# A change to a kernel

A Trainium2 kernel in Tile. Each change is traced through the code before it is run; then its result is given, and at the end why.

## The inputs

From the reference program:

~~~python
D_MODEL = 1024
BATCH = 1
SEQ = 2048
DEPTH = 1
DEC_BATCH = 8
DEC_SEQ = 4
PAST_LEN = 8192
PAGE_SIZE = 128
HEAD_DIM = 64
N_ATT_HEADS = 8
ATT_WIDTH = N_ATT_HEADS * HEAD_DIM
ATT_SCALE = HEAD_DIM ** -0.5
DILATED_GROUPS = ((128, 1), (512, 4), (2048, 16))
WINDOW_MAX = 2048
BAND_BLOCK = 128
ROPE_THETA = 10000.0
N_RET_HEADS = 4
RET_QK_DIM = 64
RET_V_DIM = 128
RET_QK_WIDTH = N_RET_HEADS * RET_QK_DIM
RET_V_WIDTH = N_RET_HEADS * RET_V_DIM
RET_CHUNK = 128
MIX_WIDTH = RET_V_WIDTH + ATT_WIDTH
IN_WIDTHS = (RET_QK_WIDTH, RET_QK_WIDTH, RET_V_WIDTH, RET_V_WIDTH, ATT_WIDTH, ATT_WIDTH, ATT_WIDTH)
IN_WIDTH = 2 * RET_QK_WIDTH + 2 * RET_V_WIDTH + 3 * ATT_WIDTH
D_FF = -(-8 * D_MODEL // (3 * 256)) * 256
N_MOD = 6
EPS = 1e-6
kernel_name = 'hymba_retention_dilated_attn_step'
_drawn_inputs = setup_inputs
def setup_inputs(seed: int = 0) -> dict:
    key = jax.random.key(seed)
    ks = jax.random.split(key, 18)
    buf = min(WINDOW_MAX, PAST_LEN)
    def nrm(k, shape, scale):
        return jax.random.normal(k, shape, jnp.float32) * scale
    return {
        'x_prompt': nrm(ks[0], (BATCH, SEQ, D_MODEL), 1.0),
        'x_sample': nrm(ks[1], (DEC_BATCH, DEC_SEQ, D_MODEL), 1.0),
        'cache_attn_k': nrm(ks[2], (DEPTH, DEC_BATCH, buf, N_ATT_HEADS, HEAD_DIM), 1.0),
        'cache_attn_v': nrm(ks[3], (DEPTH, DEC_BATCH, buf, N_ATT_HEADS, HEAD_DIM), 1.0),
        'state_ret': nrm(ks[4], (DEPTH, DEC_BATCH, N_RET_HEADS, RET_QK_DIM, RET_V_DIM), 1.0),
        'c_prompt': nrm(ks[5], (BATCH, D_MODEL), 1.0),
        'c_sample': nrm(ks[6], (DEC_BATCH, D_MODEL), 1.0),
        'w_ada': nrm(ks[7], (DEPTH, D_MODEL, N_MOD * D_MODEL), 0.5 * D_MODEL ** -0.5),
        'b_ada': nrm(ks[8], (DEPTH, N_MOD * D_MODEL), 0.02),
        'norm1_g': 1.0 + nrm(ks[9], (DEPTH, D_MODEL), 0.02),
        'w_in': nrm(ks[10], (DEPTH, D_MODEL, IN_WIDTH), D_MODEL ** -0.5),
        'w_out': nrm(ks[11], (DEPTH, MIX_WIDTH, D_MODEL), MIX_WIDTH ** -0.5),
        'norm2_g': 1.0 + nrm(ks[12], (DEPTH, D_MODEL), 0.02),
        'w_gate': nrm(ks[13], (DEPTH, D_MODEL, D_FF), D_MODEL ** -0.5),
        'w_up': nrm(ks[14], (DEPTH, D_MODEL, D_FF), D_MODEL ** -0.5),
        'w_down': nrm(ks[15], (DEPTH, D_FF, D_MODEL), D_FF ** -0.5),
        'final_g': 1.0 + nrm(ks[16], (D_MODEL,), 0.02),
    }
def setup_inputs(seed=0):
    import zlib
    import numpy as np
    out = dict(_drawn_inputs(seed))
    spreads = {}
    factors = {'cache_attn_k': 2.982, 'norm2_g': 8.0, 'final_g': 2.853}
    for name, (base, spread) in spreads.items():
        noise = np.random.default_rng([zlib.crc32(name.encode()), seed]).standard_normal(out[name].shape)
        drawn = base * np.exp(spread * noise) if base else spread * noise
        out[name] = jnp.asarray(drawn.astype(out[name].dtype))
    for name, factor in factors.items():
        out[name] = (out[name] * factor).astype(out[name].dtype)
    return out
~~~

## The kernel

This version passes the check below. Parts that the changes do not touch are left out, as marked.

~~~python
from contextlib import ExitStack
import concourse.bass as bass
import concourse.tile as tile
from concourse import mybir
from concourse._compat import with_exitstack
F32 = mybir.dt.float32
F32R = mybir.dt.float32r
AF = mybir.ActivationFunctionType
ALU = mybir.AluOpType
PSUM = bass.MemoryType.PSUM
DRAM = bass.MemoryType.DRAM
T, DM, NS, NB, NT4 = 2048, 1024, 32, 8, 4
HD, NAH, NRH, RV = 64, 8, 4, 128
DFF, NFF = 2816, 22
EPS = 1e-6
# ... lines 16 to 84 left out
def hybrid_step(ctx: ExitStack, tc: tile.TileContext, i: dict, o: dict):
    nc = tc.nc
    pe, act, dve, pool, sp = nc.tensor, nc.scalar, nc.vector, nc.gpsimd, nc.sync
    def f32(ap):
        return ap.bitcast(F32)
    def rr(ap):
        return ap.bitcast(F32R)
    def dma(dst, src, q=None):
# ... lines 93 to 106 left out
        def pools(name, bufs, space=None):
# ... lines 108 to 145 left out
    def rotate(dst, src, tab, kind, tmp_pool, np_, name):
        t1 = tmp_pool.tile([np_, 512], F32, tag="rt1", name="rt1")
        t2 = tmp_pool.tile([np_, 512], F32, tag="rt2", name="rt2")
# ... lines 149 to 176 left out
    def phase_in(after):
# ... lines 178 to 206 left out
        xts, xns, s3s = {}, {}, {}
# ... lines 208 to 246 left out
                    t = wraw.tile([128, 512], F32, tag="raw", name="raw")
# ... lines 248 to 294 left out
        B = {}
# ... lines 296 to 309 left out
        def rest_mm(x):
            n, q = divmod(x, 4)
            hi, lo = B.pop(("s", x))
            if q == 0:
                B["p"] = psz.tile([128, 512], F32, tag="z", name="adaps")
# ... lines 315 to 338 left out
        def sumsq(x, key, np_):
            s3 = s3s[key] = sm.tile([128, 3], F32, tag="s3", name="s3")[0:np_]
# ... lines 341 to 383 left out
        def xs_b():
# ... lines 385 to 391 left out
            for b in range(NB):
# ... lines 393 to 395 left out
                dve.tensor_tensor(tv[:, :, b], tv[:, :, b], b_, ALU.add)
            tf = t[:, 0:2, :].rearrange("p a n -> p (a n)").rearrange("p (k n) -> p k n", k=8)
            act.copy(hsT[:, :, 0:32], tf)
            dve.tensor_tensor(hsT[:, :, 32:64], tf, f32(hsT[:, :, 0:32]), ALU.subtract)
        def qk_out(t, which, z):
# ... lines 401 to 403 left out
            pool.tensor_tensor(lo, z, f32(hi), ALU.subtract)
# ... lines 405 to 421 left out
        def gemm(t, j, part=None, between=None):
# ... lines 423 to 428 left out
            elif t in EARLY:
# ... lines 430 to 440 left out
        def evac(t, c, ps):
# ... lines 442 to 449 left out
            elif c == 1:
# ... lines 451 to 453 left out
            elif c == 2:
# ... lines 455 to 457 left out
            elif c in (3, 4):
# ... lines 459 to 463 left out
            else:
# ... lines 465 to 470 left out
                pool.tensor_tensor(v[:, :, 0:64], zv, f32(v[:, :, 64:128]), ALU.subtract)
# ... lines 472 to 478 left out
        def sample_chunk(c, j):
# ... lines 480 to 485 left out
            s = zp.tile([128, 512], F32, tag="z", name="zs")[0:NS]
            act.copy(s, ps[32:64, :])
            dve.tensor_tensor(s, ps[0:32, :], s, ALU.add)
            if c in (0, 3, 4):
                rotate(s, s, rots[:, 1 if c else 0].rearrange("p (o a) v d -> p o a v d", o=1), max(0, c - 2), rp, NS, "s")
            elif c == 2:
# ... lines 492 to 519 left out
        at = {
            2: [(load_x, 1)],
            3: [(wl,)],
            4: [(norm_a, 0), (wl,), (load_bada, AO[3])],
            5: [(wl,)],
            6: [(norm_x, 0)],
# ... lines 526 to 533 left out
        for x in range(18):
# ... lines 535 to 540 left out
            n, q = divmod(x - 4 - ML, 4)
# ... lines 542 to 545 left out
            n, q = divmod(x - 3 - ML, 4)
            if 0 <= n < 4 and q == 0:
                ada_sum(n)
            for f, *a in at.get(x, ()):
# ... lines 550 to 570 left out
        for j, (hf, c) in enumerate(jobs):
            final = j == len(jobs) - 1
            late = j >= len(jobs) - 2
            if final:
                close_weights()
            elif late:
                close_early()
            for s in range(8):
                t = hf * 8 + s
                if late:
                    next(after)
# ... lines 582 to 585 left out
                m = {(0, 0): s + 2, (0, 4): s, (0, 5): s + 8}.get((hf, c))
                end = 8 if c == 0 else 16
                first = hf == 0 and c == 0
# ... lines 589 to 596 left out
                if first and s == 5:
                    load_xs()
                    sumsq(XS["x"], "s", NS)
# ... lines 600 to 609 left out
                if late:
                    next(after)
                if hf == 0 and 1 <= j <= 4:
# ... lines 613 to 618 left out
                elif j == 0 and s == 7:
# ... lines 620 to 632 left out
            if hf == 0:
# ... lines 634 to 637 left out
    def attention(after):
# ... lines 639 to 682 left out
        def row_max(h, gi):
# ... lines 684 to 687 left out
            for step, t0, prev, _, _, mc in groups[gi]:
# ... lines 689 to 698 left out
            for s, n, mc, off in todo:
                dve.tensor_tensor_reduce(out=junk[:, off - n:off], in0=s, in1=mask[:, 256 - n:256], scale=1.0, scalar=-3.0e38,
                                         op0=ALU.add, op1=ALU.max, accum_out=d["m"][:, mc:mc + 1])
# ... lines 702 to 716 left out
        def stats2(h):
# ... lines 718 to 723 left out
            dve.scalar_tensor_tensor(n[:, 1], r[:, 0], -1.0, f32(n[:, 0]), ALU.mult, ALU.subtract)
# ... lines 725 to 729 left out
        def weights(h, gi):
# ... lines 731 to 740 left out
            for x, (step, t0, _, nxt, kt, _) in enumerate(groups[gi]):
# ... lines 742 to 758 left out
            (dve if gi in DV[h] else pool).tensor_tensor(lo[:, 0:off], p[:, 0:off], f32(hi[:, 0:off]), ALU.subtract)
            return h, gi, hi, lo
        ACC = {}
        def values(h, gi, hi, lo):
# ... lines 763 to 770 left out
            for j, (step, t0, _, nxt, kt, _) in enumerate(groups[gi]):
                n = 256 if nxt else 128
                for e in range(n // 128):
                    q0 = t0 + 128 * step * e
                    cs = slice(off + 128 * e, off + 128 * e + 128)
                    if step == 16:
                        todo.append(("d", slice(128 * j, 128 * j + 128), step, kt, cs))
                    else:
                        todo.append((q0 // 512, q0 % 512 // (128 if step == 1 else 1), step, kt, cs))
                off += n
            for x, (b, oc, step, kt, cs) in enumerate(todo):
# ... lines 782 to 789 left out
                if step == 16:
                    o_ = ACC[b][:, oc]
                elif step == 4:
                    o_ = ACC[b][:, 128 * oc:128 * oc + 128]
                else:
                    o_ = ACC[b].rearrange("p (r w i) -> p w r i", r=4, w=4)[:, oc]
                ph, pl = hi[:, cs], lo[:, cs]
# ... lines 797 to 804 left out
            elif (gi - 4) % 4 == 3:
                s = slice(512 * bank, 512 * bank + 512)
                y = d["y"][:, s].rearrange("p (i r) -> p r i", r=4)
                dve.tensor_tensor(y, ACC.pop(bank)[0:66].rearrange("p (r i) -> p r i", r=4), y, ALU.add)
# ... lines 809 to 841 left out
        def ones(t):
            for x, v in ((3, 1.0), (2, 0.0)):
                dve.tensor_scalar(t[x][64:66], zero[64:66, 0:1].to_broadcast([2, T]), v, None, ALU.add)
# ... lines 845 to 862 left out
        def early(h):
            for x in range(10):
                row_max(h, 2 * x)
                row_max(h, 2 * x + 1)
                yield
            for f in (stats1, stats1w, None, stats1r, None, stats2, stats2w, None, stats2r):
                if f:
                    f(h)
                yield
        WAIT = 7
        C1 = 25
        for _ in range(WAIT):
            yield
        calls = WAIT
        for _ in early(0):
# ... lines 878 to 881 left out
            yield
        ahead = early(1)
        while calls < 32:
            calls += 1
            if calls >= C1:
                next(ahead)
            yield
# ... lines 889 to 903 left out
        for t in [v16] + v1s + v4s:
            pool.tensor_scalar(t[:, :, 128:130], zero[:, 0:32].rearrange("p (b d) -> p b d", d=2), 1.0, None, ALU.add)
# ... lines 906 to 913 left out
        for n in range(last + 8):
            tick()
            h, s = divmod(n, NG)
# ... lines 917 to 920 left out
            next(ahead, None)
# ... lines 922 to 949 left out
            if n == NAH * NG - 1:
                while closes:
                    closes.pop()()
                close_right()
                next(after)
            if n == last:
                close_left()
            if n >= NAH * NG:
                next(after)
        settle()
        close_low()
    def mixing(after, R):
# ... lines 962 to 975 left out
        S = {}
        def r0_(c):
            if c < 16:
                z = zin.tile([128, 1280], F32, tag="z", name="rz")
                kT = qkp.tile([128, 2, 128], F32, tag="kT", name="rkT")
                cs = slice(c * 128, c * 128 + 128)
                for e in range(2):
                    dma(qpad[c % 5][64 * e:64 * e + 64, e::2], d_rT[0:256, cs].rearrange("(k e d) n -> e d k n", e=2, d=64)[e])
                dma(kT, d_rT[256:512, cs].rearrange("(k p) n -> p k n", p=128))
                dma(z, d_r[cs, :])
# ... lines 986 to 998 left out
        def r3(c):
# ... lines 1000 to 1006 left out
            up = pR.tile([128, 2, 256], F32, tag="r", name="rup")
            for pr in range(2):
                pe.matmul(up[:, pr], d["kz"][:, pr * 128:(pr + 1) * 128], z[:, 256 + pr * 256:512 + pr * 256], start=(pr == 0),
# ... lines 1010 to 1014 left out
            pool.tensor_tensor(st4[:, 1], st4[:, 0], epx, ALU.add)
            pool.tensor_tensor(st4[:, 2], st4[:, 1], nhalf, ALU.pow)
            for h in range(4):
                pr, off = h // 2, 64 * (h % 2)
                r = rs[off:off + 64, pr, :]
                u = up[off:off + 64, pr, off * 2:off * 2 + 128]
                if c:
                    dve.scalar_tensor_tensor(r, r, _gpow(h, 128), u, ALU.mult, ALU.add)
# ... lines 1023 to 1035 left out
        def sa1():
# ... lines 1037 to 1043 left out
            for e in range(2):
                ps = slice(64 * e, 64 * e + 64)
                src = pt[ps, 0:128].rearrange("p (k b t) -> p k b t", k=4, t=4)
                hi, lo = (qb[ps].rearrange("p (k x) -> p k x", k=4)[:, :, 0:512].rearrange("p k (b y) -> p k b y", y=64)
                          [:, :, :, 32 * a + 4 * e:32 * a + 4 * e + 4] for a in range(2))
                act.copy(hi, src)
                todo.append((lo, src, hi))
            for lo, src, hi in todo:
                dve.tensor_tensor(lo, src, f32(hi), ALU.subtract)
# ... lines 1053 to 1084 left out
        def sr5():
# ... lines 1086 to 1089 left out
            pool.tensor_scalar(st4s[:, 1], st4s[:, 0], 1.0 / RV, EPS, ALU.mult, ALU.add)
# ... lines 1091 to 1098 left out
        def sr6():
# ... lines 1100 to 1104 left out
            dve.tensor_tensor(mixs[:, 0:4, 32:64], v, f32(mixs[:, 0:4, 0:32]), ALU.subtract)
# ... lines 1106 to 1110 left out
        def su(b):
# ... lines 1112 to 1116 left out
            for h in range(4):
                pr, off = h // 2, 64 * (h % 2)
                r = st0[off:off + 64, b, pr, :]
                dve.scalar_tensor_tensor(r, r, _gpow(h, 4), pu[off:off + 64, pr * 256 + 2 * off:pr * 256 + 2 * off + 128], ALU.mult,
                                         ALU.add)
# ... lines 1122 to 1124 left out
        raw, KT, VH, B = {}, {}, {}, {}
        def load_kv(which, x, t=None):
            if not 0 <= x < NP:
                return
            b, n = divmod(x, 7)
            if t is None:
                t = kvp.tile([128, 512], F32, tag=which, name=f"s{which}")
            raw[which, x] = t
# ... lines 1133 to 1137 left out
            if which == "v" and n == 0:
                vn = raw["n", b] = sw1.tile([4, 512], F32, tag="vn", name="vn")
                dma(vn, d_zs[4 * b:4 * b + 4, 2560:3072])
        def k_T(x):
            k = raw.pop(("k", x))
# ... lines 1143 to 1149 left out
            dve.tensor_tensor(kl, v, f32(kh), ALU.subtract)
            KT[x] = (kh, kl)
        def scores(x):
            b, n = divmod(x, 7)
            kh, kl = KT.pop(x)
            if n == 0:
                B[b] = dict(S=swk.tile([32, 900], F32, tag="S", name="sS"), m=sms.tile([32, 4], F32, tag="m", name="sm"))
            if n in (0, 4):
                B[b]["ps"] = pS.tile([128, 512], F32, tag="s", name="sps")
            d = B[b]
# ... lines 1160 to 1169 left out
            if n in (3, 6):
                hf = n // 4
                w = 388 if hf else 512
                S_ = d["S"][:, 512 * hf:512 * hf + w]
                dve.tensor_tensor(S_, ps[32:64, 0:w], smask[:, 512 * hf:512 * hf + w], ALU.add)
                dve.tensor_tensor_reduce(out=S_, in0=ps[0:32, 0:w], in1=S_, scale=1.0, scalar=-3.0e38, op0=ALU.add,
                                         op1=ALU.max, accum_out=d["m"][:, hf:hf + 1])
# ... lines 1177 to 1182 left out
        def weights_T(b):
            S_ = B[b]["S"]
# ... lines 1185 to 1188 left out
            PT = B[b]["PT"] = swk.tile([128, 8, 64], F32R, tag="PT", name="PT")
# ... lines 1190 to 1192 left out
            dve.tensor_tensor(PT[:, 0:7, 32:64], pv, f32(PT[:, 0:7, 0:32]), ALU.subtract)
            dve.tensor_tensor(PT[0:4, 7, 32:64], pt[0:4, 224:256], f32(PT[0:4, 7, 0:32]), ALU.subtract)
        def v_split(x):
            b, n = divmod(x, 7)
            v = raw.pop(("v", x))
# ... lines 1198 to 1200 left out
            pool.tensor_tensor(vl, v, f32(vh), ALU.subtract)
            VH[x] = (vh, vl)
            if n == 0:
                vn = raw.pop(("n", b))
# ... lines 1205 to 1207 left out
                pool.tensor_tensor(vnl, vn, f32(vnh), ALU.subtract)
                VH["n", b] = (vnh, vnl)
        def values(x):
            b, n = divmod(x, 7)
            d = B[b]
# ... lines 1213 to 1217 left out
            if n == 6:
# ... lines 1219 to 1222 left out
                dve.tensor_tensor(t, po[0:32], t, ALU.add)
                dve.scalar_tensor_tensor(t, t, d["m"][:, 3:4], sblk, ALU.mult, ALU.mult)
        def gather(b):
            t = B.pop(b)["t"]
# ... lines 1227 to 1231 left out
            dve.tensor_tensor(mixs[:, 4:8, 32 + 4 * b:36 + 4 * b], v, f32(mixs[:, 4:8, 4 * b:4 * b + 4]), ALU.subtract)
# ... lines 1233 to 1253 left out
        yield
# ... lines 1255 to 1259 left out
        def ret(t):
            k, p = divmod(t, 2)
# ... lines 1262 to 1287 left out
        zs = tre.tile([NS, 2560], F32, name="zs")
        pool.memset(qz, 0.0)
        pool.memset(qd, 0.0)
        for t in range(RPRE):
# ... lines 1292 to 1298 left out
            yield
# ... lines 1300 to 1303 left out
        for s in range(-RLEAD, NP + VL + 2 + VD):
# ... lines 1305 to 1344 left out
            b, n = divmod(s - 7 - KL, 7)
# ... lines 1346 to 1349 left out
            b, n = divmod(s - VL - 8 - VD, 7)
# ... lines 1351 to 1356 left out
            if s < 0:
                yield
# ... lines 1359 to 1364 left out
            if s >= S_OUT and (s < NP + KL or (s - NP - KL) % 2 == 0):
                next(after)
# ... lines 1367 to 1369 left out
    def phase_out(R, ff):
# ... lines 1371 to 1376 left out
        smo = P("osm", 4)
# ... lines 1378 to 1381 left out
        w = [wp.tile([128, 8, DM], F32R, name=f"wo{a}") for a in range(2)]
        g1 = one.tile([128, DM], F32, name="g1b")
# ... lines 1384 to 1394 left out
        def split(x):
            if x < len(halves):
# ... lines 1397 to 1406 left out
                eng.tensor_tensor(lo, m, f32(hi), ALU.subtract)
                load(x + 3)
        def load_x(t):
            x = Xs[t] = xp.tile([128, DM], F32, tag="x", name="ox")
            dma(x, i["x_prompt"][0, t * 128:(t + 1) * 128, :])
        RAW = {}
        def w_load(k):
            t = RAW[k] = (xp, x1p, xnp)[k % 3].tile([128, DM], F32, tag=("x", "x1", "xn")[k % 3], name="wor")
            dma(t, i["w_out"][0, k * 128:(k + 1) * 128, :])
        def w_split(k):
            t = RAW.pop(k)
            act.copy(w[0][:, k], t)
            dve.tensor_tensor(w[1][:, k], t, f32(w[0][:, k]), ALU.subtract)
        w_load(0)
        w_load(1)
        yield
        for k in range(8):
# ... lines 1424 to 1426 left out
            elif k == 6:
                load(0)
                load(1)
                dma(g1, d_g[0:1, 0, :].to_broadcast([128, DM]))
# ... lines 1431 to 1433 left out
            yield
        def stage1(t):
            pss = PSS[t] = [R["a"].tile([128, 512], F32, tag="a", name="oz") for _ in range(2)]
            for g in range(2):
                hi, lo = L.pop((t, g))
                for c in range(2):
                    cs = slice(c * 512, c * 512 + 512)
                    for k in range(4):
                        wh, wl = (a[:, 4 * g + k, cs] for a in w)
# ... lines 1443 to 1445 left out
                    yield
        def stage1e(t):
            pss = PSS.pop(t)
            x = Xs.pop(t)
            x1 = x1p.tile([128, DM], F32, tag="x1", name="x1")
            s3 = smo.tile([128, 4], F32, tag="s3", name="os3")
            xn = Xn[t] = xnp.tile([128, DM], F32, tag="xn", name="oxn")
            for c, ps in enumerate(pss):
                cs = slice(c * 512, c * 512 + 512)
                dve.tensor_tensor(x1[:, cs], ps, g1[:, cs], ALU.mult)
                dve.tensor_tensor(x1[:, cs], x1[:, cs], x[:, cs], ALU.add)
                act.activation(xn[:, cs], x1[:, cs], AF.Square, accum_out=s3[:, c:c + 1])
            later(d_x1[t * 128:(t + 1) * 128, :], x1)
            pool.tensor_tensor(s3[:, 0:1], s3[:, 0:1], s3[:, 1:2], ALU.add)
            pool.tensor_scalar(s3[:, 2:3], s3[:, 0:1], 1.0 / DM, EPS, ALU.mult, ALU.add)
            pool.tensor_tensor(s3[:, 3:4], s3[:, 2:3], nhalf[:, 0:1], ALU.pow)
            dve.tensor_scalar(xn, x1, s3[:, 3:4], None, ALU.mult)
        def stage2(t):
            xn = Xn.pop(t)
            h = h_p.tile([128, 8, 128], F32, tag="h", name="oh")
            for g in range(2):
# ... lines 1467 to 1469 left out
                for k in range(4):
# ... lines 1471 to 1474 left out
                    else:
                        dve.tensor_scalar(h[:, kk], v, modA[1][:, kk, 0:1], modB[1][:, kk, 0:1], ALU.mult, ALU.add)
            p = (t + 2) // 6
            j, q = divmod(t - TP[p], NT[p])
# ... lines 1479 to 1484 left out
        def put_out():
            for a in OUT:
                dma(*a)
            OUT.clear()
        def combine(b11, b21, b12, b22, t1, t2, t4):
            dve.tensor_tensor(t1, b12, b11, ALU.subtract)
            dve.tensor_tensor(t2, b22, t1, ALU.subtract)
            dve.tensor_tensor(b12, b22, b12, ALU.subtract)
            dve.tensor_tensor(t4, b21, t2, ALU.subtract)
# ... lines 1494 to 1500 stand in the diff
                act.copy(hi, src[x])
                pool.tensor_tensor(lo, src[x], f32(hi), ALU.subtract)
            def stage(x, dst):
                put(x, dst)
                for a in range(2):
                    OUT.append((d_B[p][a][:, x, :, qs], dst[a]))
            def out(x, dst):
                if p == 0 and x < 6:
                    put(x, [a[:, :, qs] for a in R["B"][x]])
# ... lines 1510 to 1523 stand in the diff
        def sample1():
            SM["ps"] = []
            for c in range(2):
                cs = slice(c * 512, c * 512 + 512)
                ps = R["b"].tile([128, 512], F32, tag="b", name="ozs")
                SM["ps"].append(ps)
                for a in range(2):
# ... lines 1531 to 1541 stand in the diff
                dve.tensor_tensor(x, x, t, ALU.add)
                act.activation(t, x, AF.Square, accum_out=s3[:, c:c + 1])
            later(d_x1s, SM["xs"])
            pool.tensor_tensor(s3[:, 2:3], s3[:, 0:1], s3[:, 1:2], ALU.add)
            pool.tensor_scalar(s3[:, 3:4], s3[:, 2:3], 1.0 / DM, EPS, ALU.mult, ALU.add)
            pool.tensor_tensor(s3[:, 4:5], s3[:, 3:4], nhalf[0:NS, 0:1], ALU.pow)
        def sample1x():
            dve.tensor_scalar(SM["g"], SM["xs"], SM["s3"][:, 4:5], None, ALU.mult)
        def sample2():
            xn = SM["g"]
            pt = R["b"].tile([128, 512], F32, tag="b", name="oTs")
# ... lines 1553 to 1559 stand in the diff
                dve.tensor_tensor(tv[:, :, b], v[:, :, b], modA[1][:, :, 1 + b:2 + b].to_broadcast([128, 8, 4]), ALU.mult)
# ... lines 1561 to 1567 stand in the diff
            for a, b in enumerate((hi, lo)):
                OUT.append((d_B[2][a].rearrange("p x k n -> p (x k) n")[:, :, 384:400], b.rearrange("p x k n -> p (x k) n")))
        for x in range(R["idle"]):
            yield
        P, close_a = group("right")
        R["a"] = P("opz", 4, PSUM)
        split(0)
        split(1)
        yield
        for x, _ in enumerate(stage1(order[0])):
            if x < 2:
                split(2 + x)
            yield
        stage1e(order[0])
        load_x(order[1])
        st = stage1(order[1])
        for x in range(3):
            next(st)
            if x < 2:
                split(4 + x)
            yield
        next(st)
# ... lines 1590 to 1593 left out
        R["raw"] = [pre.tile([128, DM], F32, name=f"raw{x}") for x in range(3)]
        R["ops"] = [[pre.tile([128, 4, 128], F32R, name=f"op{x}{a}") for a in range(2)] for x in range(6)]
# ... lines 1596 to 1599 left out
        R["B"] = [[pre.tile([128, 4, 256], F32R, name=f"B{x}{a}") for a in range(2)] for x in range(6)]
# ... lines 1601 to 1605 left out
        for n in range(1, 16):
            tick()
            put_out()
            if n > 1:
                for q, _ in enumerate(stage1(order[n])):
                    if q < 2:
                        split(2 * n + 2 + q)
                    if q == 1:
# ... lines 1614 to 1646 stand in the diff
        NP_ = NFF // 2
        NG = 3 * NP_
# ... lines 1649 to 1686 stand in the diff
                if p:
                    BO[p, x] = BIG[(7 * p - 7 + x) % 8]
                for a, t in enumerate(BO[p, x]):
                    dma(t[:, :, 0:NCH[p]], d_B[p][a][:, x])
        LEAD = 5
        built = [0]
        def build():
            s = built[0]
            built[0] += 1
            if s < 14 * NG:
                g_build(s)
# ... lines 1698 to 1706 stand in the diff
        build()
        yield
# ... lines 1709 to 1732 stand in the diff
            OFF.clear()
# ... lines 1734 to 1742 stand in the diff
            xh, xl = (t[:, :, 0:n] for t in BO[p, x])
            ps = R["ab"[w]].tile([128, 512], F32, tag="ab"[w], name="fg")[:, 0:n]
            for k in range(4):
                pe.matmul(ps, hi[:, k], xh[:, k], start=(k == 0), stop=False)
                pe.matmul(ps, hi[:, k], xl[:, k], start=False, stop=False)
            for k in range(4):
                pe.matmul(ps, lo[:, k], xh[:, k], start=False, stop=(k == 3))
            put_off()
            if x == 0:
                t = PT[w, 0] = up.tile([128, 400], F32, tag=f"p{w}", name="fp")[:, 0:n]
                act.copy(t, ps)
            elif x < 3:
                t = PT[w, x] = up.tile([128, 400], F32, tag=f"u{w}", name="fu")[:, 0:n]
                dve.tensor_tensor(t, ps, PT[w, x - 1], ALU.add)
            else:
                out = (None, None, None, (1, 1), (0, 0), (1, 0), (0, 1))[x]
                if w == 0:
                    v = SG[out] = sgp.tile([128, 400], F32, tag="sg", name="sg")[:, 0:n]
                else:
                    v = up.tile([128, 400], F32, tag="c", name="fc")[:, 0:n]
                dve.tensor_tensor(v, ps, PT[w, (2, 0, 2, 1)[x - 3]], ALU.add)
                if x == 3:
                    t = PT[w, 1]
                    dve.tensor_tensor(t, ps, t, ALU.add)
# ... lines 1767 to 1772 left out
                        f = 2 * j + out[0]
                        m = 128 * NT[p]
                        t0 = 128 * TP[p] + m * out[1]
                        later(d_ff[f][:, t0:t0 + m], sg[:, 0:m])
                        if m < n:
                            later(d_ff[f][:, T + 16 * out[1]:T + 16 * out[1] + 16], sg[:, m:n])
                    OFF.append(end)
            if w == 1 and x % 2:
# ... lines 1781 to 1794 stand in the diff
        def d_raw(q, x):
            if q < ND:
                hf, m = divmod(q, NP_)
                f = 2 * m + x % 2
                t = DR[q, x] = RAW[4 * (q % 2) + x]
                dma(t, i["w_down"][0, f * 128:f * 128 + 128, :] if x > 1 else d_ff[f][:, hf * HT:hf * HT + HT])
                if hf == 0 and x < 2:
                    t = DR[q, "s", x] = fsp.tile([128, 32], F32, tag="r", name="fsr")
                    dma(t, d_ff[f][:, T:T + NS])
        DB = [(0, 0), (1, 0), (2, 0), (3, 0), (2, 1), (3, 1), (0, 1), (1, 1)]
        DO = {}
        def d_build(s):
            q, idx = divmod(s, 8)
            if q >= ND:
                return
            x, h = DB[idx]
            hs = slice(512 * h, 512 * h + 512)
            src = DR[q, x][:, hs]
            if x > 1 and h == 0 and q >= NP_:
                dve.tensor_tensor(DR[q, x], DR[q, x], g2, ALU.mult)
            slot = SEQ[(14 * NG + idx) % 8] + 8 * (q % 2)
            DO[q, x, h] = hi, lo = [a.rearrange("p k n -> p (k n)") for a in OPS[slot]]
            act.copy(hi, src)
            (dve if q == 0 and idx in (3, 7) else pool).tensor_tensor(lo, src, f32(hi), ALU.subtract)
            if x < 2 and h == 0 and (q, "s", x) in DR:
# ... lines 1820 to 1822 left out
                pool.tensor_tensor(fs[:, 32:64], t, f32(fs[:, 0:32]), ALU.subtract)
        for s in range(14 * NG):
            q, idx = divmod(s, 14)
            product(s)
            if idx == 8 and q == NP_:
                b_load(2, 0)
            while built[0] < s + 1 + LEAD:
                build()
# ... lines 1831 to 1839 left out
        RAW += [dw.tile([128, DM], F32, name=f"raw{x}") for x in range(6, 8)]
        OPS += [[dw.tile([128, 4, 128], F32R, name=f"op{x}{a}") for a in range(2)] for x in range(8, 16)]
        acc = [[dw.tile([128, DM], F32, name=f"acc{hf}{t}") for t in range(8)] for hf in range(2)]
        acs = dw.tile([64, DM], F32, name="accs")
        g2 = dw.tile([128, DM], F32, name="g2b")
        fg = dw.tile([128, DM], F32, name="fgb")
        asm, g2s = (dw.tile([128, DM], F32, name=f"fsp{x}")[0:NS] for x in range(2))
        smf = P("fsm", 4)
        xo = P("fx", 3)
        while built[0] < 14 * NG + 8:
            build()
        for x in range(4):
            d_raw(1, x)
        dma(g2, d_g[0:1, 1, :].to_broadcast([128, DM]))
        dma(fg, i["final_g"].rearrange("(o d) -> o d", o=1).to_broadcast([128, DM]))
        bank = [0]
        def down(qs, t, c):
            bank[0] ^= 1
            ps = R["ab"[bank[0]]].tile([128, 512], F32, tag="ab"[bank[0]], name="fd")
            cs = slice(c * 512, c * 512 + 512)
            todo = [(q, x) for q in qs for x in range(2)]
            if t == 8:
                for y, (q, x) in enumerate(todo):
                    for a in range(2):
                        pe.matmul(ps[0:64], DO[q, "s", x], DO[q, 2 + x, c][a], start=(y == 0 and a == 0),
                                  stop=(y == len(todo) - 1 and a == 1))
                to, ps = acs[:, cs], ps[0:64]
            else:
                tt = slice(t % 4 * 128, t % 4 * 128 + 128)
                for y, (q, x) in enumerate(todo):
                    d, f = DO[q, 2 + x, c], DO[q, x, t // 4]
                    pe.matmul(ps, f[0][:, tt], d[0], start=(y == 0), stop=False)
                    pe.matmul(ps, f[0][:, tt], d[1], start=False, stop=False)
                    pe.matmul(ps, f[1][:, tt], d[0], start=False, stop=(y == len(todo) - 1))
                to = acc[qs[0] // NP_][t][:, cs]
            if qs[0] == 0:
                act.copy(to, ps)
            else:
                dve.tensor_tensor(to, ps, to, ALU.add)
        X = {}
        def rows(hf, t):
            return slice(hf * HT + t * 128, hf * HT + t * 128 + 128)
        def of(hf, t):
            return acc[hf][t] if t < 8 else asm
        def fin_load(t):
            x = X[0, t] = xo.tile([128, DM], F32, tag="x", name="fx")
            if t < 8:
                dma(x, d_x1[rows(0, t), :])
            else:
                dma(x[0:NS], d_x1s)
                for b in range(NB):
                    dma(g2s[4 * b:4 * b + 4, :], d_g[1 + b:2 + b, 1, :].to_broadcast([4, DM]))
        def fin_scale(t):
            a = of(0, t)
            if t == 8:
                act.copy(a, acs[32:64])
                dve.tensor_tensor(a, acs[0:32], a, ALU.add)
            pool.tensor_tensor(a, a, g2 if t < 8 else g2s, ALU.mult)
            pool.tensor_tensor(a, a, X[0, t] if t < 8 else X[0, t][0:NS], ALU.add)
        def fin_rms(hf, t):
            np_ = 128 if t < 8 else NS
            if hf:
# ... lines 1902 to 1908 stand in the diff
            np_ = 128 if t < 8 else NS
            x = X.pop((hf, t))[0:np_]
            dve.scalar_tensor_tensor(x, of(hf, t), X.pop(("s", hf, t))[:, 2:3], fg[0:np_], ALU.mult, ALU.mult)
            if t < 8:
                dma(o["y_prompt"][0, rows(hf, t), :], x)
            else:
                dma(o["y_sample"].rearrange("b t d -> (b t) d"), x)
        def fin0(t, step):
            if step == 0:
                fin_load(t)
            elif step == 3:
                fin_scale(t)
            elif step == 5:
                fin_rms(0, t)
            elif step == 7:
                fin_out(0, t)
        for q in range(ND - 2):
            hf = q // NP_
            for t in range(8 if hf else 9):
                for c in range(2):
                    down([q], t, c)
                if t < 8:
                    build()
                    if q == 8:
                        dma(acc[1][t], d_x1[rows(1, t), :])
                    if hf:
                        fin0(q - NP_, t)
# ... lines 1936 to 1950 stand in the diff
                fin_rms(1, LAST[n - 1])
        fin_rms(1, LAST[-1])
        fin_out(1, LAST[-2])
        fin_out(1, LAST[-1])
        close_down()
        close_gw()
        for f in R["close"]:
            f()
    def tail(R):
        ff = phase_ff(R)
        yield from phase_out(R, ff)
        for _ in ff:
            pass
    with tc.manual_schedule():
        R = {}
# ... lines 1966 to 1969 left out
        for g in (att, mix, tl):
            for _ in g:
# ... lines 1972 to 1977 left out
def kernel(**inputs):
# ... lines 1979 to 1983 left out
    def give(key, a):
        a = np.ascontiguousarray(a)
        arrays[f"in_{key}"] = a
        ins[key] = nc.dram_tensor(f"in_{key}", a.shape, mybir.dt.from_np(a.dtype), kind="ExternalInput").ap()
# ... lines 1988 to 1996 left out
    return tuple(r.results[0][f"out_{name}"] for name, _ in _OUTS)
~~~

## The check

Each version is built for the chip and then run in the instruction-level simulator with its race detector on. The run must end, and the outputs must be finite and agree with the reference within bounds. A version can fail by a data race, a semaphore race, a deadlock, NaN or inf, wrong values, a read of memory that it has not written, or a refusal by the build. The simulator fills memory that was never written with NaN and refuses most reads of bytes that still belong to an earlier tile. Tile gives a tile its slot at its first write; tiles of one tag take their slots in the order in which the code first writes them, while other ready work may be reordered; a deadlock over slots is found when the kernel is built. The race detector takes semaphore waits and drains, with what follows from them, as order. Queue order serves between TensorE's matmuls and transposes, except in the row-tile case below; on another engine it does not order a compute instruction's write after an earlier compute instruction's read, whatever the distance. It also counts as data races, when nothing orders them, two engines on one PSUM bank and 32-partition quadrant, reads included; two matmuls from different row tiles of one tiling mode into one bank and quadrant; and two Pool instructions in which different Q7 cores both read or both write the same 16 partitions, the cores being counted from each operand's start partition. A wait on an engine's compute instruction covers its earlier compute instructions. Most reads of SBUF or PSUM bytes last written under another tensor's name are refused, padding included.

## Change 1, to the kernel above

~~~diff
--- before.py
+++ after.py
@@ -1494,7 +1494,11 @@
             return [b11, t2, b12, t1, b21, t4, b22]
         def blocks(h0, h1, p, q):
             qs = slice(q * 128, q * 128 + 128)
-            t1, t2, t4 = (R["t"][0].tile([128, 4, 128], F32, tag="t", name="oc") for _ in range(3))
+            if "late" in R:
+                t1, t2 = (R["st"][2][:, 512 * x:512 * x + 512].rearrange("p (k n) -> p k n", k=4) for x in range(2))
+                t4 = f32(R["late"][6][1])
+            else:
+                t1, t2, t4 = (R["t"][0].tile([128, 4, 128], F32, tag="t", name="oc") for _ in range(3))
             src = combine(h0[:, 0:4], h0[:, 4:8], h1[:, 0:4], h1[:, 4:8], t1, t2, t4)
             def put(x, dst):
                 hi, lo = dst
@@ -1510,14 +1514,14 @@
                 else:
                     stage(x, dst)
             for x in range(4):
-                out(x, R["ops"][x])
+                out(x, R["late"][x] if "late" in R else R["ops"][x])
             def rest():
                 for x in range(4, 7):
-                    out(x, R["late"][x - 4] if "late" in R else R["ops"][x - 4])
+                    out(x, R["late"][x] if "late" in R else R["ops"][x - 4])
             HELD["rest"] = rest
         SM = {}
         def sample0():
-            SM["g"], SM["xs"] = (r[0:NS] for r in R["raw"][0:2])
+            SM["g"], SM["xs"] = (r[0:NS] for r in R["st"][0:2])
             for b in range(NB):
                 dma(SM["g"][4 * b:4 * b + 4, :], d_g[1 + b:2 + b, 0, :].to_broadcast([4, DM]))
             dma(SM["xs"], i["x_sample"].rearrange("b t d -> (b t) d"))
@@ -1531,11 +1535,11 @@
                     for k in range(8):
                         pe.matmul(ps[0:64], mixs[:, k, :], w[a][:, k, cs], start=(a == 0 and k == 0), stop=(a == 1 and k == 7))
         def sample1e():
-            s3 = SM["s3"] = smo.tile([128, 5], F32, tag="s3s", name="os3s")[0:NS]
+            s3 = SM["s3"] = R["st"][3]
             for c, ps in enumerate(SM["ps"]):
                 cs = slice(c * 512, c * 512 + 512)
                 x, g = SM["xs"][:, cs], SM["g"][:, cs]
-                t = R["raw"][2][0:NS, cs]
+                t = R["st"][2][0:NS, cs]
                 act.copy(t, ps[32:64])
                 dve.tensor_tensor(t, ps[0:32], t, ALU.add)
                 dve.tensor_tensor(t, t, g, ALU.mult)
@@ -1553,7 +1557,7 @@
             v = pt[:, 0:256].rearrange("p (k b t) -> p k b t", k=8, t=4)
             for k in range(8):
                 pe.transpose(pt[:, k * 32:(k + 1) * 32], xn[:, k * 128:k * 128 + 128], ident[0:NS, 0:NS])
-            raw = R["raw"][2]
+            raw = R["st"][2]
             t = raw[:, 0:256].rearrange("p (k n) -> p k n", k=8)
             tv = t.rearrange("p k (b t) -> p k b t", t=4)
             for b in range(NB):
@@ -1561,7 +1565,7 @@
                 dve.tensor_tensor(tv[:, :, b], tv[:, :, b], modB[1][:, :, 1 + b:2 + b].to_broadcast([128, 8, 4]), ALU.add)
             tmp = [raw[:, 256 + 64 * x:320 + 64 * x].rearrange("p (k n) -> p k n", k=4) for x in range(3)]
             src = combine(t[:, 0:4, 0:16], t[:, 4:8, 0:16], t[:, 0:4, 16:32], t[:, 4:8, 16:32], *tmp)
-            hi, lo = (a.rearrange("p k n -> p (k n)")[:, 0:448].rearrange("p (x k n) -> p x k n", x=7, k=4) for a in R["ops"][3])
+            hi, lo = (a.rearrange("p k n -> p (k n)")[:, 0:448].rearrange("p (x k n) -> p x k n", x=7, k=4) for a in R["late"][0])
             for x, b in enumerate(src):
                 act.copy(hi[:, x], b)
                 dve.tensor_tensor(lo[:, x], b, f32(hi[:, x]), ALU.subtract)
@@ -1614,33 +1618,29 @@
                         rest()
                     if n == 15 and q == Q2:
                         stage2(order[n - 1])
-            if n == 11:
-                sample2()
             if n < 15:
                 stage2(order[n - 1])
-            if n == 8:
-                sample0()
-            if n == 9:
-                sample1()
-            if 12 <= n < 16:
+            if n >= 13:
+                next(ff)
+            if n == 15:
                 next(ff)
             stage1e(order[n])
             if "b" in HELD:
                 blocks(*HELD.pop("b"))
             if n + 1 < 16:
                 load_x(order[n + 1])
-            if n == 9:
-                sample1e()
-            if n == 10:
-                sample1x()
+        sample1()
         close_w()
         put_out()
         next(ff)
+        sample0()
         tick()
         stage2(order[15])
+        next(ff)
         blocks(*HELD.pop("b"))
         rest()
         put_out()
+        R["hooks"] = {3: sample1e, 6: sample1x, 16: sample2, 20: put_out}
         settle()
         close_right()
     def phase_ff(R):
@@ -1649,38 +1649,42 @@
         RAW, OPS = R["raw"], R["ops"]
         BO = {(0, x): t for x, t in enumerate(R["B"])}
         GR, GT = {}, {}
-        SEQ = [4, 5, 6, 7, 0, 1, 2, 3]
+        SEQ = [4, 5, 0, 1, 2, 3, 6, 7]
         def g_load(q, x):
             if q < NG:
                 t = GR[q, x] = RAW[(4 * q + x) % 6].rearrange("p (k n) -> p k n", k=4)
                 src = (i["w_gate"], i["w_up"])[x % 2]
                 j, k = q % NP_, x // 2
                 dma(t, src[0, k * 512:k * 512 + 512, j * 256:j * 256 + 256].rearrange("(k p) n -> p k n", p=128))
+        def place(q, idx):
+            return divmod(idx, 2) if q else (idx % 7, idx // 7)
         def g_build(s):
             q, idx = divmod(s, 14)
-            x, w = divmod(idx, 2)
+            x, w = place(q, idx)
             a11, a21 = (GR[q, w][:, :, 128 * e:128 * e + 128] for e in range(2))
-            if x >= 1:
-                a12, a22 = (GR[q, 2 + w][:, :, 128 * e:128 * e + 128] for e in range(2))
+            a12, a22 = (GR[q, 2 + w][:, :, 128 * e:128 * e + 128] for e in range(2))
             def tmp(n):
                 t = GT[w, n] = R["t"][w].tile([128, 4, 128], F32, tag="t", name=f"s{n}")
                 return t
-            if x == 1:
+            if x == 0:
                 s1, s2 = tmp(1), tmp(2)
                 dve.tensor_tensor(s1, a21, a22, ALU.add)
                 dve.tensor_tensor(s2, s1, a11, ALU.subtract)
-            if x == 2:
+            if x == 1:
                 dve.tensor_tensor(tmp(3), a11, a21, ALU.subtract)
-            if x == 4:
-                dve.tensor_tensor(tmp(4), a12, GT[w, 2], ALU.subtract)
-            src = (a11, GT.get((w, 2)), GT.get((w, 3)), GT.get((w, 1)), a12 if x else None, a22 if x else None, GT.get((w, 4)))[x]
+            src = (a11, GT.get((w, 2)), GT.get((w, 3)), GT.get((w, 1)), a12, a22, GT.get((w, 4)))[x]
             hi, lo = OPS[SEQ[s % 8]]
             act.copy(hi, src)
             eng = dve if q < NP_ and (x == 5 or x == 2 and w == 0) else pool
             eng.tensor_tensor(lo, src, f32(hi), ALU.subtract)
-            if idx in (0, 1) and q:
+            if x == 3:
+                dve.tensor_tensor(tmp(4), a12, GT[w, 2], ALU.subtract)
+            if q == 0:
+                if idx in (11, 12):
+                    g_load(1, idx - 9)
+            elif idx in (0, 1):
                 g_load(q + 1, idx)
-            if idx in (6, 7):
+            elif idx in (6, 7):
                 g_load(q + 1, idx - 4)
         def b_load(p, x):
             if p < 3:
@@ -1698,9 +1702,9 @@
             else:
                 d_build(s - 14 * NG)
         g_load(0, 0)
+        g_load(0, 2)
+        yield
         g_load(0, 1)
-        yield
-        g_load(0, 2)
         yield
         build()
         yield
@@ -1709,24 +1713,26 @@
         P, close_g0 = group("left")
         more = P("fmore", 1)
         BO[0, 6] = [more.tile([128, 4, 256], F32R, name=f"B6{a}") for a in range(2)]
-        R["late"] = [[more.tile([128, 4, 128], F32R, name=f"late{x}{a}") for a in range(2)] for x in range(3)]
+        R["late"] = [[more.tile([128, 4, 128], F32R, name=f"late{x}{a}") for a in range(2)] for x in range(7)]
+        R["st"] = [more.tile([128, DM], F32, name=f"st{x}") for x in range(3)] + [more.tile([NS, 5], F32, name="st3")]
+        b_load(0, 6)
+        yield
+        while built[0] < LEAD:
+            build()
         yield
         Q, close_gw = group("right")
         gw = Q("fgw", 1)
         RAW += [gw.tile([128, DM], F32, name=f"raw{x}") for x in range(3, 6)]
         OPS += [[gw.tile([128, 4, 128], F32R, name=f"op{x}{a}") for a in range(2)] for x in range(6, 8)]
         Q, close_g = group("right")
+        big = Q("fbig", 1)
+        BIG = [[big.tile([128, 4, 400], F32R, name=f"B0{a}") for a in range(2)]]
         R["t"].append(Q("ftb", 3))
+        up = Q("fup", 2)
+        sgp = Q("fsg", 5)
         g_load(0, 3)
         for x in range(2):
             g_load(1, x)
-        b_load(0, 6)
-        while built[0] < LEAD:
-            build()
-        up = Q("fup", 2)
-        sgp = Q("fsg", 6)
-        big = Q("fbig", 1)
-        BIG = [[big.tile([128, 4, 400], F32R, name=f"B{x}{a}") for a in range(2)] for x in range(3)]
         OFF = []
         def put_off():
             todo = OFF[:]
@@ -1734,9 +1740,10 @@
             for f in todo:
                 f()
         PT, SG = {}, {}
+        HOOKS = R["hooks"]
         def product(s):
             q, idx = divmod(s, 14)
-            x, w = divmod(idx, 2)
+            x, w = place(q, idx)
             p, j = divmod(q, NP_)
             n = NCH[p]
             hi, lo = OPS[SEQ[s % 8]]
@@ -1781,14 +1788,16 @@
                 tick()
             if w == 1 and j == NP_ - 1 and x < 6 and p == 1:
                 b_load(2, x + 1)
-            if w == 1 and q == 0 and 2 <= x < 5:
-                b_load(1, x - 2)
+            if s in HOOKS:
+                HOOKS[s]()
+            if s == 24:
+                b_load(1, 0)
             if s == 14 * NP_ - 1:
                 close_g0()
                 R["close_B"]()
                 lp = P("fbig", 1)
-                BIG.extend([lp.tile([128, 4, 400], F32R, name=f"B{x}{a}") for a in range(2)] for x in range(3, 8))
-                for y in range(3, 7):
+                BIG.extend([lp.tile([128, 4, 400], F32R, name=f"B{x}{a}") for a in range(2)] for x in range(1, 8))
+                for y in range(1, 7):
                     b_load(1, y)
         DR, fsp = {}, R["fs"]
         ND = 2 * NP_
@@ -1902,7 +1911,7 @@
                 X[hf, t] = xo.tile([128, DM], F32, tag="x", name="ft")
             s3 = smf.tile([128, 3], F32, tag="s3", name="fs3")[0:np_]
             act.activation(X[hf, t][0:np_], of(hf, t), AF.Square, accum_out=s3[:, 0:1])
-            pool.tensor_scalar(s3[:, 1:2], s3[:, 0:1], 1.0 / DM, EPS, ALU.mult, ALU.add)
+            (dve if hf else pool).tensor_scalar(s3[:, 1:2], s3[:, 0:1], 1.0 / DM, EPS, ALU.mult, ALU.add)
             pool.tensor_tensor(s3[:, 2:3], s3[:, 1:2], nhalf[0:np_, 0:1], ALU.pow)
             X["s", hf, t] = s3
         def fin_out(hf, t):
@@ -1936,15 +1945,15 @@
                 if t in (1, 3, 5, 7):
                     d_raw(q + 2, t // 2)
         q = ND - 2
-        for t in range(3):
+        for t in range(5):
             for c in range(2):
                 down([q], t, c)
-            for _ in range(3):
+            for _ in range(2):
                 build()
-        LAST = (0, 3, 1, 4, 2, 5, 6, 7)
+        LAST = (0, 5, 1, 6, 2, 3, 7, 4)
         for n, t in enumerate(LAST):
             for c in range(2):
-                down([q + 1] if t < 3 else [q, q + 1], t, c)
+                down([q + 1] if t < 5 else [q, q + 1], t, c)
             if n > 1:
                 fin_out(1, LAST[n - 2])
             if n:
~~~

### Trace

1. Hunks in order.
   - `blocks`: in the late case t1/t2 move to `R["st"][2]` and t4 to `R["late"][6][1]`; `out` targets become `R["late"][0..6]`.
   - Sample path: its rows move from `R["raw"]` to `R["st"]`, and its operand from `ops[3]` to `late[0]`.
   - `phase_out`: the sample calls leave the n loop. `sample1` stands before `close_w`, `sample0` follows a `next(ff)`, and the rest become `R["hooks"]`. The advances of `ff` change.
   - `phase_ff`: new `SEQ`, `place`, temporaries and `g_load` order; `late` grows to 7 pairs, `st` is new, `BIG` starts with one pair, and `sgp` goes from 6 to 5.
   - `product`: hooks are called and `b_load(1, ·)` moves.
   - Tail: a DVE `tensor_scalar`, five early tiles, and a new `LAST`.

2. Does `ff` reach each creation before its use? Its segments are: (1) `g_load(0,0)`, `g_load(0,2)`; (2) `g_load(0,1)`; (3) build; (4) build; (5) left group, `late`, `st`, `b_load(0,6)`; (6) build to 5; (7) the rest. The callers run n=13, n=14 and n=15 twice, which is segments 1 to 4. After `close_w()` comes segment 5, then `sample0`, which needs `R["st"]`: it exists. Segment 6 precedes the final `blocks`. `R["hooks"]` is set before `for _ in ff` enters segment 7, where `HOOKS = R["hooks"]` stands. The names exist in time.

3. First trips of the builds. s=0 gives `place(0,0)`=(0,0), which reads `GR[0,0]` and `GR[0,2]`, both loaded in segment 1. s=1..4 stay at w=0. Slots are `SEQ`: 4, 5, 0, 1, 2, all inside the six pairs already in `R["ops"]`; slots 6 and 7 appear in segment 7 before s=6 is built. s=7 is (0,1): it needs `GR[0,1]` and `GR[0,3]`, the latter loaded in segment 7, whose loop builds s=5 at the earliest.

   Slots 0..2 in segment 6 may still be pending sources of `OUT`. `put_out()` stands before segment 5, so those DMAs precede the writes in the program.

4. Raw reuse, index `(4q+x)%6`. At q=0, idx 11, `g_load(1,2)` writes RAW 0, which held `GR[0,0]`, last read at idx 1. At idx 12, `g_load(1,3)` writes RAW 1, which held `GR[0,1]`, last read at idx 8. At q=1, idx 0 and 1 write RAW 2 and 3, whose w=0 and w=1 readers ended in q=0. idx 6 and 7 write RAW 4 and 5, read last at idx 2 and 3. For q=1, x=0 needs `GR[1,2]`, loaded at q=0 idx 11. In general idx 0 writes the buffer of (q-1, 2), whose readers end by x=5 of q-1. All loads precede their reads.

5. Do four temporaries fit three slots of `ftb`? tmp1 and tmp2 are written at x=0 and tmp3 at x=1. At x=3 `src` is tmp1, read by ACT and the subtract, and only afterwards is tmp(4) written. Tile 3, last read at x=2, is finished by then, so tmp4 takes its slot, reading tmp2. At x=6 tmp4 is the source. In the next q, tmp1 and tmp2 take the slots of tiles 1 and 2, and tmp3 at x=1 waits only for the earlier x=6. No cycle. The final `blocks` no longer takes tag "t" while builds hold it.

6. The aliased t4. `combine` writes it last, through an F32 view of the same tile. `rest` at x=5 reads it into `late[5]`; x=6 then writes `late[6][1]` as lo of b22. The write comes later in the program and is the same tile, so Tile adds the waits. The name of the bytes does not change. t1 and t2 fill 1024 columns of st[2], and `sample1e` overwrites 32 rows later. `sample2` writes each st[2] column range before reading it. SBUF-only operands go to Pool, so the GpSimd bar on PSUM in the Trainium skill's PSUM page is kept.

7. `b_load(0,6)` is now issued before the last `blocks`. Could that pair have p=0? Then x=6 would be staged after the load. `order` is left out. `late` is now used for x=0..6, and for p=0 `out` bypasses `dst` for x<6, so the code points to p≠0; it is not proven.

8. PSUM of the sample. `sample1` takes two "b" tiles and holds them until hook 3. Between them stands `stage2(order[15])`, whose pool is left out, as is the count of "b". Products s=0..6 all have w=0 and take "a"; "b" begins at s=7, after `sample1e`. `sample2` at s=16 (q=1, idx 2, w=0) takes another "b" after those are released. Only a pool of two banks, also used by stage2, would lock; that cannot be read here. `sample1` reads `w` before `close_w`, and `mixs` is not closed in any printed line between.

9. Hooks' data. `st3` columns 0 and 1 are written as accumulators before 2..4. `xs` and `g` are DMA-loaded in `sample0` on all 32 rows. `later(d_x1s, ...)` at s=3 is drained by ticks long before `close_g0` at s=153. `sample2` writes `late[0]` after its earlier DMA; `put_out` at s=20 sends to `d_B[2]`, read first by `b_load(2,0)` at q=11, idx 8.

10. `sgp` with five slots. q=0 allocates four at s=3..6; ends run at s=11..14, and ticks follow at 12, then at q=1 idx 3 and 7. q=1 takes the fifth at idx 6 and the first again at idx 8, after those ticks. Steadily, two tiles drain at each of the ticks at idx 3 and 7, and four are allocated per q. The `up` tags hold one p and two u tiles for w=0, and bufs 2 suffices.

11. `BIG`. `b_load(1,0)` at s=24 fills `BIG[0]`. At s=153 seven are added, indices 1..7, and y=1..6 loaded. `b_load(2,0)` uses 7, and (2, x+1) uses x, after product (1, x). Space: left +16384 +12288 +32, right −25600 −1600, net about +1500 bytes; left at segment 5 is about 48 KiB where `w` gave up 64. At s=153 the left side gains 25600 against 27200 saved.

12. Tail. The last q needs eight builds; t=0..3 supply them. Tiles 0..4 receive q and later q+1; 5..7 receive both. `LAST` is a permutation of 0..7. The moved `tensor_scalar` works on written SBUF columns.

13. Weighing: no printed line yields a fault. The riskiest are `b_load(0,6)` before the last pair, and the two held "b" banks over `stage2(order[15])`. The early `GR[q,2+w]` read is closed by `g_load(0, 2)` in segment 1, and the t4 alias by the x=5 before x=6 order in `rest`. The forecast is a pass, with doubt in the hidden pool sizes.

Verdict before the run: it passes the check (chance of passing: 80 in 100).

### Result

The version passed the check. It also gave the right result on a Trainium2 chip.

## Why change 1 passed

A near version deadlocked:

~~~text
DeadlockException: Deadlock detected!
Tile oc_16435 (needed by I-16438, InstTensorTensor from kernel.py::1491) is waiting for a slot of tag 't' of pool 'fta62' (bufs=3); all of that tag's slots are held by oc_16434, s1_16415, s2_16416.
If the tiles on a line above must be live at the same time, raise bufs= for their tag or give some of them another tag.
  line 2001, in kernel: with tile.TileContext(nc) as tc:
~~~

From that version to this one:

~~~diff
--- before.py
+++ after.py
@@ -1621,5 +1621,7 @@
             if n < 15:
                 stage2(order[n - 1])
-            if 12 <= n < 16:
+            if n >= 13:
+                next(ff)
+            if n == 15:
                 next(ff)
             stage1e(order[n])
~~~

Tag "t" of the pool behind `R["t"][0]` has three slots (bufs=3 in the message). `build()` for s=0 takes `s1` and `s2` in it, and these stay live until later builds read them. `blocks` without "late" wants three `oc` tiles of the same tag.

The near version advanced `ff` under `if 12 <= n < 16:`. Its third advance, the first `build()`, fell at n=14, before `if "b" in HELD:` in the same trip. The message shows the outcome: `oc_16434` held the last slot beside `s1_16415` and `s2_16416`, and `oc_16435` waited for one that only later code frees.

Here `if n >= 13:` plus `if n == 15:` makes the same four advances, but n=13 and n=14 only run `g_load`; both builds fall at n=15. No `blocks` seems to follow there: the last one comes after `stage2(order[15])`, and by then `if "late" in R:` takes t1, t2 and t4 from `R["st"]` and `R["late"]`. That the near version's trip was n=14 is likely; the setter of `HELD["b"]` is left out. The slot rule comes from the message.

The trace in hindsight. The forecast was right. Step 2 counted the advances correctly (n=13, n=14, n=15 twice, then segments 5 and 6). Step 5 closed only the end: "The final `blocks` no longer takes tag". Neither step set the `blocks` inside the n loop against the builds that hold `s1` and `s2`, which is the near version's deadlock, so the main risk was only partly closed.



Steps 7 and 8 rested on left-out lines (`order`, the pool of `stage2`, the count of "b"), and step 10 on the unprinted body of `tick`. The pass settles the `b_load(0,6)` order, the "b" banks held over `stage2(order[15])`, and the space.

To carry over. When a change shifts where an interleaved generator is advanced, list per trip which tiles of a shared tag it leaves live, and compare bufs with what the other code in that same trip first writes under that tag.
